# A change to a kernel

A Trainium2 kernel in Tile. Each change is traced through the code before it is run; then its result is given, and at the end why.

## The reference

~~~python
import jax, jax.numpy as jnp
from jax import lax
import numpy as np
D_MODEL = 1024
BATCH = 1
SEQ = 1024
DEPTH = 1
PLE_DIM = 256
EPS = 1e-6
GMLP_WIDTH = 1024
GMLP_GROUPS = 4
GMLP_GROUP_DIM = GMLP_WIDTH // GMLP_GROUPS
GMLP_CHUNK = 128
HGRN_HEADS = 8
HGRN_KEY_DIM = 128
HGRN_VAL_DIM = 128
HGRN_FORGET_WIDTH = HGRN_HEADS * HGRN_KEY_DIM
HGRN_WIDTH = HGRN_HEADS * HGRN_VAL_DIM
HGRN_CHUNK = 32
COL_SIZES = (GMLP_WIDTH, GMLP_WIDTH, GMLP_WIDTH, HGRN_FORGET_WIDTH, HGRN_FORGET_WIDTH, HGRN_WIDTH, HGRN_WIDTH, D_MODEL, D_MODEL)
IN_COLS = sum(COL_SIZES)
SPLIT_POINTS = tuple(int(c) for c in np.cumsum(COL_SIZES)[:-1])
kernel_name = "hybrid_gmlp_hgrn2_gated_block"
def rms_norm(x, g):
    xf = x.astype(jnp.float32)
    y = xf * lax.rsqrt(jnp.mean(xf * xf, axis=-1, keepdims=True) + EPS)
    return (y * g.astype(jnp.float32)).astype(x.dtype)
def layer_norm(x, g, b):
    xf = x.astype(jnp.float32)
    mu = jnp.mean(xf, axis=-1, keepdims=True)
    xc = xf - mu
    y = xc * lax.rsqrt(jnp.mean(xc * xc, axis=-1, keepdims=True) + EPS)
    return (y * g.astype(jnp.float32) + b.astype(jnp.float32)).astype(x.dtype)
def gmlp_spatial_gating(u, v, ln_g, ln_b, w_s, b_s):
    bsz, t, _ = u.shape
    n = t // GMLP_CHUNK
    v = layer_norm(v, ln_g, ln_b)
    v = v.reshape(bsz, n, GMLP_CHUNK, GMLP_GROUPS, GMLP_GROUP_DIM)
    causal = jnp.tril(jnp.ones((GMLP_CHUNK, GMLP_CHUNK), dtype=bool))
    w = jnp.where(causal[None], w_s, jnp.zeros_like(w_s))
    v = jnp.einsum('gts,bnsgc->bntgc', w, v) + b_s.T[:, :, None]
    return u * v.reshape(bsz, t, GMLP_WIDTH)
def hgrn2_chunked(q, k, g, v):
    bsz, t = q.shape[:2]
    n = t // HGRN_CHUNK
    def to_chunks(a):
        return a.reshape(bsz, n, HGRN_CHUNK, HGRN_HEADS, a.shape[-1]).transpose(1, 0, 3, 2, 4)
    qc, kc, gc, vc = to_chunks(q), to_chunks(k), to_chunks(g), to_chunks(v)
    causal = jnp.tril(jnp.ones((HGRN_CHUNK, HGRN_CHUNK), dtype=bool))[:, :, None]
    def step(state, inp):
        qb, kb, gb, vb = inp
        cum = jnp.cumsum(gb, axis=2)
        o_inter = jnp.einsum('bhtd,bhdv->bhtv', qb * jnp.exp(cum), state)
        diff = cum[:, :, :, None, :] - cum[:, :, None, :, :]
        decay = jnp.exp(jnp.where(causal, diff, -jnp.inf))
        scores = jnp.einsum('bhtd,bhsd,bhtsd->bhts', qb, kb, decay)
        o = o_inter + jnp.einsum('bhts,bhsv->bhtv', scores, vb)
        last = cum[:, :, -1:, :]
        state = jnp.exp(last[:, :, 0, :])[..., None] * state + jnp.einsum('bhsd,bhsv->bhdv', kb * jnp.exp(last - cum), vb)
        return state, o
    s0 = jnp.zeros((bsz, HGRN_HEADS, HGRN_KEY_DIM, HGRN_VAL_DIM), jnp.float32)
    _, o = lax.scan(step, s0, (qc, kc, gc, vc))
    return o.transpose(1, 0, 3, 2, 4).reshape(bsz, t, HGRN_HEADS, HGRN_VAL_DIM)
def setup_inputs(seed: int = 0) -> dict:
    key = jax.random.key(seed)
    ks = jax.random.split(key, 20)
    f32 = jnp.float32
    def nrm(k, shape, scale):
        return jax.random.normal(k, shape, f32) * scale
    return {
        "x": nrm(ks[0], (BATCH, SEQ, D_MODEL), 1.0),
        "p": nrm(ks[1], (DEPTH, BATCH, SEQ, PLE_DIM), 1.0),
        "w_in": nrm(ks[2], (DEPTH, D_MODEL, IN_COLS), D_MODEL ** -0.5),
        "gmlp_ln_g": 1.0 + nrm(ks[3], (DEPTH, GMLP_WIDTH), 0.05),
        "gmlp_ln_b": nrm(ks[4], (DEPTH, GMLP_WIDTH), 0.02),
        "gmlp_w_s": nrm(ks[5], (DEPTH, GMLP_GROUPS, GMLP_CHUNK, GMLP_CHUNK), 0.5 * GMLP_CHUNK ** -0.5),
        "gmlp_b_s": 1.0 + nrm(ks[6], (DEPTH, GMLP_GROUPS, GMLP_CHUNK), 0.05),
        "hgrn_lb_logits": nrm(ks[7], (DEPTH + 1, HGRN_FORGET_WIDTH), 0.5),
        "hgrn_norm_g": 1.0 + nrm(ks[8], (DEPTH, HGRN_HEADS, HGRN_VAL_DIM), 0.05),
        "w_branch_a": nrm(ks[9], (DEPTH, GMLP_WIDTH, D_MODEL), GMLP_WIDTH ** -0.5),
        "w_branch_b": nrm(ks[10], (DEPTH, HGRN_WIDTH, D_MODEL), HGRN_WIDTH ** -0.5),
        "w_out": nrm(ks[11], (DEPTH, D_MODEL, D_MODEL), D_MODEL ** -0.5),
        "g_pre": 1.0 + nrm(ks[12], (DEPTH, D_MODEL), 0.05),
        "g_post": 1.0 + nrm(ks[13], (DEPTH, D_MODEL), 0.05),
        "w_ple": nrm(ks[14], (DEPTH, PLE_DIM, D_MODEL), PLE_DIM ** -0.5),
        "w_ple_gate": nrm(ks[15], (DEPTH, D_MODEL, D_MODEL), D_MODEL ** -0.5),
        "b_ple_gate": nrm(ks[16], (DEPTH, D_MODEL), 0.02),
        "g_ple": 1.0 + nrm(ks[17], (DEPTH, D_MODEL), 0.05),
    }
def reference(x, p, w_in, gmlp_ln_g, gmlp_ln_b, gmlp_w_s, gmlp_b_s, hgrn_lb_logits, hgrn_norm_g,
              w_branch_a, w_branch_b, w_out, g_pre, g_post, w_ple, w_ple_gate, b_ple_gate, g_ple):
    bsz, t, _ = x.shape
    lower_bounds = jnp.cumsum(jax.nn.softmax(hgrn_lb_logits.astype(jnp.float32), axis=0), axis=0)
    for i in range(DEPTH):
        h = rms_norm(x, g_pre[i])
        proj = h @ w_in[i]
        u, v, z_a, q, f, inp, z_b, a_a, a_b = jnp.split(proj, SPLIT_POINTS, axis=-1)
        y_a = gmlp_spatial_gating(jax.nn.gelu(u, approximate=False), jax.nn.gelu(v, approximate=False),
                                  gmlp_ln_g[i], gmlp_ln_b[i], gmlp_w_s[i], gmlp_b_s[i])
        y_a = (y_a * jax.nn.silu(z_a)) @ w_branch_a[i]
        lb = lower_bounds[i]
        forget = lb + (1.0 - lb) * jax.nn.sigmoid(f.astype(jnp.float32))
        k_in = (1.0 - forget).reshape(bsz, t, HGRN_HEADS, HGRN_KEY_DIM)
        log_f = jnp.log(forget).reshape(bsz, t, HGRN_HEADS, HGRN_KEY_DIM)
        q_h = (jax.nn.silu(q.astype(jnp.float32)) * (HGRN_KEY_DIM ** -0.5)).reshape(bsz, t, HGRN_HEADS, HGRN_KEY_DIM)
        v_h = inp.astype(jnp.float32).reshape(bsz, t, HGRN_HEADS, HGRN_VAL_DIM)
        o = hgrn2_chunked(q_h, k_in, log_f, v_h)
        o = rms_norm(o, hgrn_norm_g[i]).reshape(bsz, t, HGRN_WIDTH).astype(x.dtype)
        y_b = (o * jax.nn.silu(z_b)) @ w_branch_b[i]
        merged = jax.nn.sigmoid(a_a) * y_a + jax.nn.sigmoid(a_b) * y_b
        x = x + rms_norm(merged @ w_out[i], g_post[i])
        e = p[i].astype(x.dtype) @ w_ple[i]
        gate = jax.nn.sigmoid(x @ w_ple_gate[i] + b_ple_gate[i])
        x = x + rms_norm(e * gate, g_ple[i])
    return x
_first_inputs = setup_inputs
def setup_inputs(seed=0):
    import zlib
    import numpy as np
    out = dict(_first_inputs(seed))
    spreads = {}
    factors = {}
    for name, (base, spread) in spreads.items():
        noise = np.random.default_rng([zlib.crc32(name.encode()), seed]).standard_normal(out[name].shape)
        drawn = base * np.exp(spread * noise) if base else spread * noise
        out[name] = __import__('jax').numpy.asarray(drawn.astype(out[name].dtype))
    for name, factor in factors.items():
        out[name] = (out[name] * factor).astype(out[name].dtype)
    return out
_narrow_inputs = setup_inputs
def setup_inputs(seed=0):
    out = dict(_narrow_inputs(seed))
    wider = {'gmlp_ln_g': 12.0, 'gmlp_ln_b': 12.0, 'gmlp_b_s': 3.9, 'b_ple_gate': 12.0}
    for name, times in wider.items():
        mean = out[name].mean()
        out[name] = (mean + times * (out[name] - mean)).astype(out[name].dtype)
    return out
_drawn_inputs = setup_inputs
def setup_inputs(seed=0):
    import zlib
    import numpy as np
    out = dict(_drawn_inputs(seed))
    spreads = {}
    factors = {}
    for name, (base, spread) in spreads.items():
        noise = np.random.default_rng([zlib.crc32(name.encode()), seed]).standard_normal(out[name].shape)
        drawn = base * np.exp(spread * noise) if base else spread * noise
        out[name] = __import__('jax').numpy.asarray(drawn.astype(out[name].dtype))
    for name, factor in factors.items():
        out[name] = (out[name] * factor).astype(out[name].dtype)
    return out
~~~

## The kernel

This version passes the check below. Parts that the changes do not touch are left out, as marked.

~~~python
from contextlib import ExitStack
import concourse.bass as bass
import concourse.tile as tile
from concourse import mybir
from concourse.masks import make_identity
from concourse._compat import with_exitstack
F32 = mybir.dt.float32
F32R = mybir.dt.float32r
I32 = mybir.dt.int32
U8 = mybir.dt.uint8
AF = mybir.ActivationFunctionType
ALU = mybir.AluOpType
AX = mybir.AxisListType
P = 128
T = 1024
D = 1024
NK = D // P
NT = T // P
NH = 8
# ... lines 20 to 27 stand in the diff
QSCALE = 128.0 ** -0.5
COL_U, COL_V, COL_ZA, COL_Q, COL_F, COL_I, COL_ZB, COL_AA, COL_AB = range(0, 9 * 1024, 1024)
@with_exitstack
def hybrid_block(
    ctx: ExitStack,
    tc: tile.TileContext,
# ... lines 34 to 37 left out
    gmlp_ln_b: bass.AP,
    gmlp_w_s: bass.AP,
    gmlp_b_s: bass.AP,
# ... lines 41 to 52 left out
):
# ... lines 54 to 56 left out
    w_ple, w_ple_gate, gmlp_w_s = w_ple[0], w_ple_gate[0], gmlp_w_s[0]
    def pool(name, **kw):
        stack = ExitStack()
        return stack, stack.enter_context(tc.tile_pool(name=name, **kw))
    base = ctx.enter_context(tc.tile_pool(name="base", bufs=1))
    dram = ctx.enter_context(tc.tile_pool(name="dram", bufs=1, space=bass.MemoryType.DRAM))
    psd = ctx.enter_context(tc.tile_pool(name="psd", bufs=4, space=bass.MemoryType.PSUM))
    pss = ctx.enter_context(tc.tile_pool(name="pss", bufs=4, space=bass.MemoryType.PSUM))
    wst, wp = pool("wp", bufs=2)
    b_sp = [dram.tile([P, T], F32, name=f"b_sp{j}") for j in range(8)]
    ga_sp = [dram.tile([P, T], F32, name=f"ga_sp{j}") for j in range(8)]
    bf_sp = [dram.tile([P, 2, T], F32, name=f"bf_sp{j}") for j in range(4)]
    v_sp = [dram.tile([P, 8, P], F32, name=f"v_sp{j}") for j in range(8)]
    f_sp = [dram.tile([P, T], F32, name=f"f_sp{j}") for j in range(8)]
# ... lines 71 to 77 stand in the diff
    wo_sp = {n: dram.tile([P, 4, 512], F32, name=f"wo_{n}") for n in ("t1", "t2", "t3", "t4")}
    e_sp = [dram.tile([P, 2, D], F32, name=f"e_sp{t}") for t in range(NT // 2)]
    gb_sp = [dram.tile([P, T], F32, name=f"gb_sp{j}") for j in range(8)]
    ident = base.tile([P, P], F32, name="ident")
    cst, cp = pool("consts", bufs=1)
    sst, sp = pool("setup", bufs=1)
# ... lines 84 to 91 left out
    def small():
        return pss.tile([P, 512], F32, tag="small", name="small")
    for _ in range(WARM):
        wps = small()
        nc.tensor.matmul(out=wps, lhsT=warm[:, 0:P], rhs=warm, start=True, stop=True)
    def transpose(o, i):
        n = i.shape[0]
        nc.tensor.transpose(out=o, in_=i, identity=ident[:n, :n])
    def rsqrt(pl, v, n, tag):
# ... lines 101 to 103 left out
        nc.vector.tensor_scalar(out=y.bitcast(I32), in0=v.bitcast(I32), scalar1=-0.5,
                                scalar2=float(0x5F3759DF), op0=ALU.mult, op1=ALU.add)
        nc.vector.tensor_scalar(out=vh, in0=v, scalar1=-0.5, scalar2=None, op0=ALU.mult)
        for _ in range(3):
# ... lines 108 to 112 left out
            nc.vector.scalar_tensor_tensor(out=y, in0=a, scalar=1.5, in1=y, op0=ALU.add, op1=ALU.mult)
        return y
    def rms_scale(pl, ssq, n, width, tag):
        v = pl.tile([P, n], F32, tag=f"{tag}m", name=f"{tag}m")
        nc.vector.tensor_scalar(out=v, in0=ssq, scalar1=1.0 / width, scalar2=EPS, op0=ALU.mult, op1=ALU.add)
        return rsqrt(pl, v, n, tag)
    def split(hi, lo, src):
        nc.scalar.copy(out=hi, in_=src)
        nc.vector.tensor_tensor(out=lo, in0=src, in1=hi.bitcast(F32), op=ALU.subtract)
    def split_dve(hi, lo, src):
        nc.vector.tensor_copy(out=hi, in_=src)
        nc.vector.tensor_tensor(out=lo, in0=src, in1=hi.bitcast(F32), op=ALU.subtract)
    def weight_load(src):
        raw = wp.tile([P, NK, P], F32, tag="raw", name="raw", bufs=RAWS)
        nc.sync.dma_start(out=raw, in_=src.rearrange("(k p) c -> p k c", p=P))
        return raw
    def unit(k):
        return [wp.tile([P, 512], F32R, tag=n, name=n, bufs=UNITS).rearrange("p (k c) -> p k c", k=k)
                for n in ("hi", "lo")]
    def weight_split(raw, splitter):
        parts = []
        for kh in range(2):
            parts.append(unit(4))
            splitter(*parts[-1], raw[:, 4 * kh:4 * kh + 4, :])
        return (lambda k: parts[k // 4][0][:, k % 4, :]), (lambda k: parts[k // 4][1][:, k % 4, :])
    def weights(src):
        return weight_split(weight_load(src), split)
    def accumulate(ps, w, act, parts):
# ... lines 141 to 159 left out
    def wide_load(w, kh, c0, pl=None, tag="raw"):
        raw = (pl or wp).tile([P, 4, 256], F32, tag=tag, name=tag, bufs=RAWS)
        nc.sync.dma_start(out=raw, in_=w[kh * 512:(kh + 1) * 512, c0:c0 + 256].rearrange("(k p) c -> p k c", p=P))
        return raw
    def units_of(a, splitter):
        parts = []
# ... lines 166 to 170 left out
        (ah, al), (hi, lo) = lhs, rhs
# ... lines 172 to 186 left out
    qg = cp.tile([P, NH], F32, name="qg")
# ... lines 188 to 190 left out
    ones = cp.tile([P, P], F32, name="ones")
    mask0 = cp.tile([P, 8, 16], U8, name="mask0")
    masks = {(H, d): cp.tile([P, 64 * (4 - d)], U8, name=f"mask{H}_{d}") for H in (2, 8) for d in (1, 2, 3)}
    dmask = cp.tile([P, 8, 32], U8, name="dmask")
# ... lines 195 to 197 left out
    for tp in range(4):
        nc.sync.dma_start(out=pins[:, 2 * tp:2 * tp + 2, :],
                          in_=p[tp * 256:(tp + 1) * 256, :].rearrange("(t p) c -> p t c", p=P))
        if tp % 3 == 0:
            s = slice(tp // 3 * 512, tp // 3 * 512 + 512)
            raw = wp.tile([P, 2, 512], F32, tag="raw", name="raw", bufs=RAWS)
            nc.sync.dma_start(out=raw, in_=w_ple[:, s].rearrange("(k p) c -> p k c", p=P))
            split(*(a[:, :, s] for a in wple), raw)
        pt = small()
# ... lines 207 to 229 left out
    for quarter in range(4):
# ... lines 231 to 235 left out
        if quarter < 2:
            raw = wide_load(w_in, quarter, COL_I)
        ssq = sp.tile([P, 2], F32, name=f"ssq{quarter}")
        for i, t in enumerate(ts):
            sq = sp.tile([P, D], F32, tag="sq", name="sq")
# ... lines 241 to 247 left out
        for kp in range(NK // 2):
            pt = small()
# ... lines 250 to 252 left out
            for i in range(2):
                k = 2 * kp + i
                hi, lo = (a(k, q0, 256) for a in hT)
                src = pt[:, i * 256:(i + 1) * 256]
# ... lines 257 to 261 left out
    rows = kp.tile([32, P], F32, name="rows")
# ... lines 263 to 302 left out
    for H in (2, 8):
# ... lines 304 to 314 left out
    def run(steps):
        for _ in steps:
            pass
# ... lines 318 to 336 left out
        nc.scalar.copy(out=r, in_=ps)
# ... lines 338 to 357 left out
    def token_pair(w0, c0, b, sink):
# ... lines 359 to 382 left out
        def result(i, half, banks, kept, own=False):
# ... lines 384 to 391 left out
        s1 = combine(a[0, 1], a[1, 1], ALU.add, room("S"))
        prod(last, a[1, 0], b["b21"])
        result(0, 0, last, p1)
        s2 = combine(s1, a[0, 0], ALU.subtract, room("S2"))
        prod(chain, s2, b["t2"], True)
        u2 = keep(chain)
        prod(b5, s1, b["t1"])
        s3 = combine(a[0, 0], a[0, 1], ALU.subtract, s1)
        prod(chain, s3, b["t3"], True)
        u3 = keep(chain)
        s4 = combine(a[1, 0], s2, ALU.subtract, s2)
        prod(b4, a[1, 1], b["t4"])
        result(1, 1, b5, u3, True)
        prod(b5, s4, b["b22"], True)
# ... lines 406 to 408 left out
    sust, su = pool("sums", bufs=1)
    def join_tile(tag="q", bufs=4):
        return su.tile([P, 512], F32, tag=tag, name=tag, bufs=bufs)
    t4 = []
    def join(b, k):
        o = join_tile()
        nc.vector.tensor_tensor(out=o, in0=b[0][:, k, :].bitcast(F32), in1=b[1][:, k, :].bitcast(F32), op=ALU.add)
        return o
    def sums(k):
        b12, t1 = join(blk[0, 1], k), join(blk[0, 0], k)
        nc.vector.tensor_tensor(out=t1, in0=b12, in1=t1, op=ALU.subtract)
        split(t_blk[0][0][:, k, :], t_blk[0][1][:, k, :], t1)
        t2 = join(blk[1, 1], k)
        nc.vector.tensor_tensor(out=b12, in0=t2, in1=b12, op=ALU.subtract)
        split(t_blk[2][0][:, k, :], t_blk[2][1][:, k, :], b12)
        nc.vector.tensor_tensor(out=t2, in0=t2, in1=t1, op=ALU.subtract)
        split(t_blk[1][0][:, k, :], t_blk[1][1][:, k, :], t2)
        t4.append(join_tile("t4", 4))
        b21 = join(blk[1, 0], k)
        nc.vector.tensor_tensor(out=t4[k], in0=b21, in1=t2, op=ALU.subtract)
# ... lines 429 to 434 left out
    t4_blk = slot(xp, "x01", [P, 4, 512], "t3")
    for k in range(4):
        split(t4_blk[0][:, k, :], t4_blk[1][:, k, :], t4[k])
    sust.close()
    h_blocks = {"b11": blk[0, 0], "b21": blk[1, 0], "b22": blk[1, 1], "t4": t4_blk,
                "t1": t_blk[0], "t2": t_blk[1], "t3": t_blk[2]}
    token_pair(COL_I, 512, h_blocks, to_heads)
    wst2, wk = pool("w_out_sums", bufs=1)
    for k in range(4):
# ... lines 444 to 449 left out
        for n, t in (("t1", t12[:, 0]), ("t2", t12[:, 1]), ("t3", t34[:, 0]), ("t4", t34[:, 1])):
            nc.gpsimd.dma_start(out=wo_sp[n][:, k, :], in_=t)
    def gelu_norm(c0, g, r):
        nc.scalar.activation(out=r, in_=r, func=AF.Gelu)
        to_norm(c0, g, r)
    token_pair(COL_V, 0, h_blocks, gelu_norm)
    wst2.close()
    kst, kp = pool("sp_setup", bufs=1)
# ... lines 458 to 464 stand in the diff
    nc.vector.tensor_copy(out=wT.rearrange("p g t -> p (g t)"), in_=pw)
    nc.gpsimd.affine_select(out=wT, in_=wT, pattern=[[0, 4], [1, P]], compare_op=ALU.is_ge,
                            fill=0.0, base=0, channel_multiplier=-1)
    nc.gpsimd.dma_start(out=wT_sp, in_=wT)
# ... lines 469 to 476 stand in the diff
    for half in range(2):
        pb = small()
        for i in range(4):
            j = 4 * half + i
            g = j // 2
            nc.tensor.matmul(out=pb[:, i * P:(i + 1) * P], lhsT=lnb[:, j * P:(j + 1) * P],
                             rhs=rs[:, g * P:(g + 1) * P], start=True, stop=False)
            nc.tensor.matmul(out=pb[:, i * P:(i + 1) * P], lhsT=ones[0:1, :],
                             rhs=bs[:, g * P:(g + 1) * P], start=False, stop=True)
# ... lines 486 to 490 left out
    var = tk.tile([P, 8], F32, name="var")
    for n in range(8):
        nc.vector.bn_aggr(out=mv[:, n, :], in_=stats[:, n, :, :])
    nc.vector.tensor_scalar(out=var, in0=mv[:, :, 1], scalar1=EPS, scalar2=None, op0=ALU.add)
    nc.vector.tensor_copy(out=rv, in_=rsqrt(tk, var, 8, "ln"))
# ... lines 496 to 521 stand in the diff
                     lambda a: a.rearrange("p (b two) -> p b two", two=2)[:, :, 1])
        nc.vector.tensor_tensor(out=pairs0, in0=even(K), in1=odd(Qp), op=ALU.mult)
        yield
        def pair_level(l, G):
            H = 1 << l
            nb = 64 // H
            n = T // (2 * H)
            qv = Qp.rearrange("p (b two h) -> p b two h", two=2, h=H)
            kv = K.rearrange("p (b two h) -> p b two h", two=2, h=H)
            gv = G.rearrange("p (b two) -> p b two", two=2)
            if l:
                pl = small()
                for c in range(8):
                    for b in range(nb):
# ... lines 536 to 557 stand in the diff
            gv = G.rearrange("p (b j) -> p b j", j=4)
            X = gp.tile([P, n, 6, H], F32, tag="X", name="X")
            W = gp.tile([P, n, 2], F32, tag="W", name="W")
            Gn = gp.tile([P, n], F32, tag=f"Gq{H}", name=f"Gq{H}")
            def g(j, w=1):
                return gv[:, :, j:j + w].broadcast_to([P, n, H]) if w == 1 else \
                    gv[:, :, j:j + w].unsqueeze(3).broadcast_to([P, n, w, H])
            nc.scalar.copy(out=X[:, :, 0:3, :], in_=qv[:, :, 1:4, :])
            nc.vector.tensor_tensor(out=X[:, :, 3:5, :], in0=qv[:, :, 2:4, :], in1=g(1, 2), op=ALU.mult)
            nc.vector.tensor_tensor(out=X[:, :, 5, :], in0=X[:, :, 4, :], in1=g(1), op=ALU.mult)
            yield
            w = 8 // H
            pl = small()[:, 0:384]
            for c in range(8):
                for b in range(4):
                    i = 4 * c + b
# ... lines 574 to 579 stand in the diff
            nc.vector.tensor_tensor(out=Gn, in0=gv[:, :, 0], in1=W[:, :, 0], op=ALU.mult)
            yield
            plv = pl.rearrange("p (b j h) -> p b j h", j=6, h=H)
            nv = near.rearrange("p c (b j h) -> p (c b) j h", j=4, h=H)
            for d, j0 in ((1, 0), (2, 3), (3, 5)):
                nc.vector.copy_predicated(
# ... lines 586 to 645 stand in the diff
            o = po[c // 4][:, (c % 4) * P:(c % 4 + 1) * P]
# ... lines 647 to 673 stand in the diff
        return w.rearrange("(k two p) c -> two p k c", two=2, p=P)
    def product(o, a, b, onto=False):
        wh, wl = unit(4)
        split(wh, wl, a)
        for k in range(4):
            for i, (w, x_) in enumerate(((wh, b[1]), (wh, b[0]), (wl, b[0]))):
# ... lines 680 to 684 left out
    def keep(src):
        o = quarter_tile()
        nc.scalar.copy(out=o, in_=src)
        return o
    def pair(a11, a21, a12, a22, b, post, out=None, mid=None):
        chain, b4, b5, last = (big() for _ in range(4))
        def sum_tile(tag):
            return pp.tile([P, 4, P], F32, tag=tag, name=tag, bufs=1)
        def result(i, half, x_, y, room):
            o = out(i, half) if out else room
            nc.vector.tensor_tensor(out=o, in0=x_, in1=y, op=ALU.add)
            post(i, half, o)
        product(chain, a11, b["b11"])
        p1 = keep(chain)
        yield
        s1 = combine(a21, a22, ALU.add, sum_tile("S"))
        product(b4, a22, b["t4"])
        yield
        if mid:
            mid()
        s2 = combine(s1, a11, ALU.subtract, sum_tile("S2"))
        product(chain, s2, b["t2"], True)
        u2 = keep(chain)
        yield
        product(b5, s1, b["t1"])
        yield
        s3 = combine(a11, a21, ALU.subtract, s1)
        product(chain, s3, b["t3"], True)
        u3 = keep(chain)
        yield
        s4 = combine(a12, s2, ALU.subtract, s2)
        product(last, a12, b["b21"])
        result(1, 1, b5, u3, quarter_tile())
        yield
        product(b5, s4, b["b22"], True)
# ... lines 720 to 722 left out
        yield
    def weight_pair(w, c0, b, post):
        yield from weight_product(pair_load(w, c0), b, post)
    def pair_load(w, c0):
        r = []
        for half in w:
            r.append(wp.tile([P, 4, 256], F32, tag="raw", name="raw", bufs=RAWS))
# ... lines 730 to 735 left out
    def fill(tag, src, shape, name):
        b = slot(*at(tag), shape, name)
        n = shape[1] // 2
        for k in (0, n):
            raw = wp.tile([P, n, shape[2]], F32, tag="raw", name="raw", bufs=RAWS)
            nc.sync.dma_start(out=raw, in_=src[:, k:k + n, :])
            split(*(a[:, k:k + n, :] for a in b), raw)
        return b
    h_blocks = {"b11": blk[0, 0], "b21": blk[1, 0], "b22": blk[1, 1], "t4": t4_blk,
                "t1": t_blk[0], "t2": t_blk[1], "t3": t_blk[2]}
    w_in_halves = row_halves(w_in)
    def reload(src, half):
        o = quarter_tile()
        nc.sync.dma_start(out=o, in_=src[:, half * 512:(half + 1) * 512])
        return o
    def stored(dst, half, q):
        nc.gpsimd.dma_start(out=dst[:, half * 512:(half + 1) * 512], in_=q)
    def projection(kind, jp):
        def forget(i, half, q):
            h = 2 * jp + i
            nc.scalar.activation(out=q, in_=q, func=AF.Sigmoid)
            nc.scalar.activation(out=q, in_=q, func=AF.Identity, scale=oml[:, h:h + 1], bias=lb[:, h:h + 1])
            stored(f_sp[h], half, q)
        def query(i, half, q):
            nc.scalar.activation(out=q, in_=q, func=AF.Silu)
            stored(q_sp[2 * jp + i], half, q)
        def gate_of(dst):
            def post(i, half, q):
                nc.scalar.activation(out=q, in_=q, func=AF.Sigmoid)
                stored(dst[2 * jp + i], half, q)
            return post
        def unit_u(i, half, q):
            nc.scalar.activation(out=q, in_=q, func=AF.Gelu)
            stored(u_sp[2 * jp + i], half, q)
        def mix_b(i, half, q):
            nc.scalar.activation(out=q, in_=q, func=AF.Silu)
            nc.vector.tensor_tensor(out=q, in0=q, in1=reload(b_sp[2 * jp + i], half), op=ALU.mult)
# ... lines 773 to 779 stand in the diff
            vt = v.rearrange("p (n t) -> p n t", n=4)
            nc.sync.dma_start(out=vt, in_=vn_sp[jp][:, 4 * half:4 * half + 4, i * P:(i + 1) * P])
            for n in range(4):
                nc.scalar.activation(out=vt[:, n, :], in_=vt[:, n, :], func=AF.Identity,
                                     scale=rv[:, 4 * half + n:4 * half + n + 1], bias=mu_r[:, 4 * half + n:4 * half + n + 1])
            nc.scalar.activation(out=q, in_=q, func=AF.Silu)
            pt = small()
            for n in range(4):
                nc.tensor.matmul(out=pt[:, n * P:(n + 1) * P], lhsT=vt[:, n, :], rhs=wT_j, start=True, stop=True)
            nc.vector.scalar_tensor_tensor(out=vt, in0=pt.rearrange("p (n t) -> p n t", n=4), scalar=ln_g[:, j:j + 1],
                                           in1=badd_j[:, i, :].unsqueeze(1).broadcast_to([P, 4, P]),
                                           op0=ALU.mult, op1=ALU.add)
            nc.vector.tensor_tensor(out=q, in0=q, in1=v, op=ALU.mult)
# ... lines 793 to 809 stand in the diff
            nc.sync.dma_start(out=badd_j, in_=badd_sp[:, 2 * jp:2 * jp + 2, :])
        c0, post = {"F": (COL_F, forget), "Q": (COL_Q, query), "U": (COL_U, unit_u), "ZA": (COL_ZA, mix_a),
                    "ZB": (COL_ZB, mix_b), "AA": (COL_AA, gate_of(ga_sp)), "AB": (COL_AB, gate_of(gb_sp))}[kind]
        return weight_pair(w_in_halves, c0 + jp * 256, h_blocks, post)
    order = ("F0 Q0 U0 ZA0 F1 Q1 U1 ZA1 U2 ZA2 F2 Q2 ZB0 U3 ZA3 F3 Q3 AA0 ZB1 AA1 AA2 AA3 ZB2 AB0 AB1 AB2 ZB3 AB3").split()
# ... lines 815 to 851 stand in the diff
    for n, tag in (("b11", "x00"), ("t4", "x01"), ("t2", "t1"), ("t1", "t0"), ("t3", "t2"), ("b21", "x10"), ("b22", "x11")):
        if n in PARTED:
            a_blocks[n] = slot(*at(tag), [P, 4, 512], f"a_{n}")
            for part, src in zip(a_blocks[n], af_parts[n]):
                nc.sync.dma_start(out=part.bitcast(F32), in_=src)
        else:
            a_blocks[n] = fill(tag, af_sp[n], [P, 4, 512], f"a_{n}")
    mst, mp = pool("merged", bufs=1)
# ... lines 860 to 864 left out
    for jp in range(4):
        def post_a(i, half, q):
            j = 2 * jp + i
            nc.vector.tensor_tensor(out=merged(j, half), in0=pairs_of(q), in1=pairs_of(reload(ga_sp[j], half)),
                                    op=ALU.mult)
        if jp:
            first = pair_load(row_parity(w_branch_a), jp * 256)
        run(weight_product(first, a_blocks, post_a))
    first = weight_load(cols(w_branch_b, 0, 0))
    B = [fill(tag, bf_sp[k], [P, 2, T], f"B{k}") for k, tag in enumerate(("x00", "x01", "t1", "t0"))]
# ... lines 875 to 878 left out
    for j in range(8):
        py = dense_tile()
        w = weight_split(first, split)
        for parts in ((((0, 512),), ((512, 512),)) if j == 7 else (((0, 512), (512, 512)),)):
            accumulate(py, w, (B_part(0), B_part(1)), parts)
        if j < 7:
            first = weight_load(cols(w_branch_b, 0, j + 1))
        if j < 3:
            n, tag = (("b11", "t2"), ("t4", "x10"), ("t2", "x11"))[j]
            o_blocks[n] = fill(tag, wo_sp[n] if j else wo[0][:, :, 0:512], [P, 4, 512], f"wo_{n}")
        for half in range(2):
            q = reload(gb_sp[j], half)
            nc.vector.tensor_tensor(out=q, in0=py[half], in1=q, op=ALU.mult)
            nc.vector.tensor_tensor(out=merged(j, half), in0=pairs_of(q), in1=merged(j, half), op=ALU.add)
    def rest_of_blocks():
        for n, tag, src in (("t1", "x00", wo_sp["t1"]), ("t3", "x01", wo_sp["t3"]),
                            ("b21", "t1", wo[1][:, :, 0:512]), ("b22", "t0", wo[1][:, :, 512:1024])):
            o_blocks[n] = fill(tag, src, [P, 4, 512], f"wo_{n}")
    op = pp
    x1 = [mt[t // 4][:, t // 2 % 2, :, :].rearrange("p k t -> p (k t)")[:, t % 2 * D:(t % 2 + 1) * D] for t in range(NT)]
    gpo = mp.tile([P, D], F32, name="gpo")
    nc.sync.dma_start(out=gpo, in_=g_post.partition_broadcast(P)[:, 0, :])
    def sum_squares(src, tag):
# ... lines 902 to 908 stand in the diff
    def x1_norm(t):
        xt = [reload(x[t * P:(t + 1) * P, :], half) for half in range(2)]
        r = rms_scale(op, sum_squares(x1[t], "po"), 1, D, "post")
        nc.vector.scalar_tensor_tensor(out=x1[t], in0=x1[t], scalar=r[:, 0:1], in1=gpo, op0=ALU.mult, op1=ALU.mult)
        for half in range(2):
            s = x1[t][:, half * 512:(half + 1) * 512]
            nc.vector.tensor_tensor(out=s, in0=s, in1=xt[half], op=ALU.add)
    def x1T(t):
        tag = ("x01h", "x01l", "t1h", "t1l")[t % 4]
        parts = at(tag)[0].tile([P, 2, 8, P], F32R, tag=tag, name="x1T")
        for g in range(2):
            pt = small()
            for i in range(4):
                k = 4 * g + i
                transpose(pt[:, i * P:(i + 1) * P], x1[t][:, k * P:(k + 1) * P])
            split(*(parts[:, n, 4 * g:4 * g + 4, :] for n in range(2)), pt.rearrange("p (k t) -> p k t", k=4))
        return parts
    for tp in range(4):
        m = mt[tp // 2][:, tp % 2, :, :]
        run(pair(m[:, 0:4, 0:P], m[:, 0:4, P:2 * P], m[:, 4:8, 0:P], m[:, 4:8, P:2 * P], o_blocks,
# ... lines 929 to 931 left out
        if tp == 3:
            wg = []
            for k, tag in enumerate(("t2", "x10", "x11", "x00")):
                wg.append(fill(tag, w_ple_gate[2 * k * P:(2 * k + 2) * P, :].rearrange("(k p) c -> p k c", p=P),
# ... lines 936 to 941 left out
    gpl, bbc = ([quarter_tile() for _ in range(2)] for _ in range(2))
    for h in range(2):
        s = slice(h * 512, (h + 1) * 512)
        nc.sync.dma_start(out=bbc[h], in_=b_ple_gate.partition_broadcast(P)[:, 0, s])
        nc.sync.dma_start(out=gpl[h], in_=g_ple.partition_broadcast(P)[:, 0, s])
    def gate(parts, t, pieces):
        ps = dense_tile() if len(pieces) == 2 else None
        out = []
        for c0, n in pieces:
            o = ps[c0 // 512] if ps is not None else small()[:, 0:n]
            for k in range(NK):
                wh, wl = (a[:, k % 2, c0:c0 + n] for a in wg[k // 2])
                nc.tensor.matmul(out=o, lhsT=parts[:, 1, k, :], rhs=wh, start=(k == 0), stop=False)
                nc.tensor.matmul(out=o, lhsT=parts[:, 0, k, :], rhs=wl, start=False, stop=False)
                nc.tensor.matmul(out=o, lhsT=parts[:, 0, k, :], rhs=wh, start=False, stop=(k == NK - 1))
            out.append(o)
        return out
    xT.append(x1T(1))
    for t in range(NT):
# ... lines 961 to 964 left out
        if t + 2 < NT:
            xT.append(x1T(t + 2))
        e, gt = (wp.tile([P, D], F32, tag="raw", name="gt", bufs=RAWS) for _ in range(2))
        nc.sync.dma_start(out=e, in_=e_sp[t // 2][:, t % 2, :])
        s2 = op.tile([P, 3], F32, tag="pl2", name="pl2", bufs=2)
        ssq = op.tile([P, 1], F32, tag="pl1", name="pl1", bufs=2)
        for i, (c0, n) in enumerate(pieces):
            s = slice(c0, c0 + n)
            row = slice(c0 % 512, c0 % 512 + n)
# ... lines 974 to 980 stand in the diff
        r = rms_scale(op, ssq, 1, D, "ple")
        for h in range(2):
            s = slice(h * 512, (h + 1) * 512)
            nc.vector.scalar_tensor_tensor(out=x1[t][:, s], in0=gt[:, s], scalar=r[:, 0:1], in1=x1[t][:, s],
                                           op0=ALU.mult, op1=ALU.add)
# ... lines 986 to 992 left out
_INS = ['x', 'p', 'w_in', 'gmlp_ln_g', 'gmlp_ln_b', 'gmlp_w_s', 'gmlp_b_s', 'hgrn_lb_logits', 'hgrn_norm_g',
        'w_branch_a', 'w_branch_b', 'w_out', 'g_pre', 'g_post', 'w_ple', 'w_ple_gate', 'b_ple_gate', 'g_ple']
_OUTS = [((1, 1024, 1024), 'float32')]
def kernel(**inputs):
# ... lines 997 to 999 left out
    from concourse import mybir as _mybir
    from concourse.bass_utils import run_bass_kernel_spmd as _run
    nc = _bacc.Bacc("TRN2", target_bir_lowering=False, num_devices=1)
    arrays, args = {}, []
    for name in _INS:
        a = _np.ascontiguousarray(inputs[name])
        arrays[f"in_{name}_dram"] = a
        args.append(nc.dram_tensor(f"in_{name}_dram", a.shape, _mybir.dt.from_np(a.dtype), kind="ExternalInput").ap())
    for i, (shape, dtype) in enumerate(_OUTS):
        dt = _mybir.dt.from_np(_np.dtype(dtype))
        args.append(nc.dram_tensor(f"out_{i}_dram", shape, dt, kind="ExternalOutput").ap())
# ... lines 1011 to 1014 left out
~~~

## The check

Each version is built for the chip and then run in the instruction-level simulator with its race detector on. The run must end, and the outputs must be finite and agree with the reference within bounds. A version can fail by a data race, a semaphore race, a deadlock, NaN or inf, wrong values, a read of memory that it has not written, or a refusal by the build. The simulator fills memory that was never written with NaN and refuses most reads of bytes that still belong to an earlier tile. Tile gives a tile its slot at its first write; tiles of one tag take their slots in the order in which the code first writes them, while other ready work may be reordered; a deadlock over slots is found when the kernel is built.

## Change 1, to the kernel above

~~~diff
--- before.py
+++ after.py
@@ -20,8 +20,7 @@
 RAWS = 3
 UNITS = 5
 QS = 8
-HEAD_RATE = 1.62
-PART_RATE = 1.3
+QX = 2
 PARTED = ("b11", "t2", "t3", "b22")
 WARM = 4
 EPS = 1e-6
@@ -71,7 +70,7 @@
     q_sp = [dram.tile([P, T], F32, name=f"q_sp{j}") for j in range(8)]
     u_sp = [dram.tile([P, T], F32, name=f"u_sp{j}") for j in range(8)]
     vn_sp = [dram.tile([P, 8, 256], F32, name=f"vn_sp{j}") for j in range(4)]
-    af_sp = {n: dram.tile([P, 4, 512], F32, name=f"af_{n}") for n in ("b11", "b21", "b22", "t1", "t2", "t3", "t4")}
+    af_sp = {n: dram.tile([P, 4, 512], F32, name=f"af_{n}") for n in ("b21", "t1", "t4")}
     af_parts = {n: [dram.tile([P, 4, 512], F32, name=f"af_{n}{m}") for m in "hl"] for n in PARTED}
     wT_sp = dram.tile([P, 4, P], F32, name="wT_sp")
     badd_sp = dram.tile([P, 8, P], F32, name="badd_sp")
@@ -458,7 +457,7 @@
     wT = kp.tile([P, 4, P], F32, name="wT")
     badd = kp.tile([P, 8, P], F32, name="badd")
     ws = kp.tile([P, 4, P], F32, name="ws")
-    nc.sync.dma_start(out=ws, in_=gmlp_w_s.rearrange("g t s -> t g s"))
+    nc.gpsimd.dma_start(out=ws, in_=gmlp_w_s.rearrange("g t s -> t g s"))
     pw = small()
     for g in range(4):
         transpose(pw[:, g * P:(g + 1) * P], ws[:, g, :])
@@ -469,8 +468,8 @@
     lnb = kp.tile([1, D], F32, name="lnb")
     bs = kp.tile([1, 512], F32, name="bs")
     rs = kp.tile([1, 512], F32, name="rs")
-    nc.sync.dma_start(out=lnb, in_=gmlp_ln_b)
-    nc.sync.dma_start(out=bs, in_=gmlp_b_s.rearrange("o g t -> o (g t)"))
+    nc.gpsimd.dma_start(out=lnb, in_=gmlp_ln_b)
+    nc.gpsimd.dma_start(out=bs, in_=gmlp_b_s.rearrange("o g t -> o (g t)"))
     pr = small()
     nc.tensor.matmul(out=pr[0:1, :], lhsT=ones[:, 0:1], rhs=wT.rearrange("p g t -> p (g t)"), start=True, stop=True)
     nc.vector.tensor_copy(out=rs, in_=pr[0:1, :])
@@ -496,26 +495,34 @@
     nc.vector.scalar_tensor_tensor(out=mu_r, in0=mv[:, :, 0], scalar=-1.0, in1=rv, op0=ALU.mult, op1=ALU.mult)
     tst.close()
     pst, pp = pool("posts", bufs=1)
-    def quarter_tile(tag="q", bufs=QS):
-        return pp.tile([P, 512], F32, tag=tag, name=tag, bufs=bufs)
+    rooms = [0, []]
+    def quarter_tile(dtype=F32):
+        rooms[0] += 1
+        if rooms[1] and rooms[0] % 5 == 0:
+            return rooms[1][0].tile([P, 512], dtype, tag="qx", name="qx", bufs=QX)
+        return pp.tile([P, 512], dtype, tag="q", name="q", bufs=QS)
     gst, gp = pool("hgrn", bufs=1)
+    rooms[1].append(gp)
     sc = gp.tile([P, 8, P], F32, name="sc")
     near = gp.tile([P, 8, 32], F32, name="near")
     for x_ in (sc, near):
         nc.gpsimd.memset(x_, 0.0)
+    pending = []
+    def load_head(h):
+        r = []
+        for tag, src in (("F", f_sp[h]), ("Q", q_sp[h])):
+            r.append(gp.tile([P, T], F32, tag=tag, name=tag))
+            nc.sync.dma_start(out=r[-1], in_=src)
+        return r
     def head(h):
-        F, Q = (gp.tile([P, T], F32, tag=n, name=n) for n in "FQ")
-        V = gp.tile([P, 8, P], F32, tag="V", name="V")
-        for t, src in ((F, f_sp[h]), (Q, q_sp[h]), (V, v_sp[h])):
-            nc.sync.dma_start(out=t, in_=src)
-        yield
+        F, Q = load_head(h)
         K = gp.tile([P, T], F32, tag="K", name="K")
         Qp = gp.tile([P, T], F32, tag="Qp", name="Qp")
         nc.scalar.activation(out=K, in_=F, func=AF.Copy, bias=1.0, scale=-1.0)
         nc.vector.tensor_tensor(out=Qp, in0=Q, in1=F, op=ALU.mult)
-        yield
+        while pending:
+            pending.pop()()
         nc.vector.tensor_tensor(out=Q, in0=Q, in1=K, op=ALU.mult)
-        yield
         early = gp.tile([P, 8, P], F32, tag="st", name="early").rearrange("p c d -> p (c d)")
         pairs0 = early[:, 0:512]
         even, odd = (lambda a: a.rearrange("p (b two) -> p b two", two=2)[:, :, 0],
@@ -536,22 +543,20 @@
                         s0 = c * P + 2 * H * b
                         nc.tensor.matmul(out=pl[2 * H * b:2 * H * b + H, c * H:(c + 1) * H], lhsT=K[:, s0:s0 + H],
                                          rhs=Qp[:, s0 + H:s0 + 2 * H], start=True, stop=True)
+                yield
                 for b in range(nb):
                     s0 = 2 * H * b
                     nc.scalar.copy(out=sc[s0:s0 + H, :, s0 + H:s0 + 2 * H],
                                    in_=pl[s0:s0 + H, 0:8 * H].rearrange("p (c t) -> p c t", c=8))
-                yield
             nc.vector.tensor_tensor(out=qv[:, :, 1, :], in0=qv[:, :, 1, :],
                                     in1=gv[:, :, 0].unsqueeze(2).broadcast_to([P, n, H]), op=ALU.mult)
-            if not l:
-                yield
             nc.vector.tensor_tensor(out=kv[:, :, 0, :], in0=kv[:, :, 0, :],
                                     in1=gv[:, :, 1].unsqueeze(2).broadcast_to([P, n, H]), op=ALU.mult)
             Gn = gp.tile([P, n], F32, tag=f"G{l}", name=f"G{l}") if l else early[:, 512:1024]
             nc.vector.tensor_tensor(out=Gn, in0=gv[:, :, 0], in1=gv[:, :, 1], op=ALU.mult)
             yield
             return Gn
-        def quad_level(H, G):
+        def quad_level(H, G, more=None, then=None):
             n = T // (4 * H)
             qv = Qp.rearrange("p (b j h) -> p b j h", j=4, h=H)
             kv = K.rearrange("p (b j h) -> p b j h", j=4, h=H)
@@ -574,6 +579,8 @@
                     nc.tensor.matmul(out=pl[32 * b:32 * b + 32, c * 48:(c + 1) * 48], lhsT=K[:, i * 32:(i + 1) * 32],
                                      rhs=X[:, i * w:(i + 1) * w, :, :].rearrange("p b j h -> p (b j h)"),
                                      start=True, stop=True)
+            if more:
+                more()
             nc.vector.tensor_tensor(out=qv[:, :, 1, :], in0=qv[:, :, 1, :], in1=g(0), op=ALU.mult)
             nc.vector.tensor_tensor(out=W[:, :, 1], in0=gv[:, :, 2], in1=gv[:, :, 3], op=ALU.mult)
             nc.vector.tensor_tensor(out=W[:, :, 0], in0=gv[:, :, 1], in1=W[:, :, 1], op=ALU.mult)
@@ -586,60 +593,59 @@
                     out=nv[:, :, d:4, :].rearrange("p b j h -> p b (j h)"),
                     mask=masks[H, d].rearrange("p (b x) -> p b x", b=8 * w),
                     data=plv[:, :, j0:j0 + 4 - d, :].rearrange("p b j h -> p b (j h)"))
-            yield
+            if then:
+                then()
             nc.vector.tensor_tensor(out=qv[:, :, 2, :], in0=X[:, :, 3, :], in1=g(0), op=ALU.mult)
             nc.vector.tensor_tensor(out=qv[:, :, 3, :], in0=X[:, :, 5, :], in1=g(0), op=ALU.mult)
-            yield
             nc.vector.tensor_tensor(out=kv[:, :, 0:2, :], in0=kv[:, :, 0:2, :],
                                     in1=W.unsqueeze(3).broadcast_to([P, n, 2, H]), op=ALU.mult)
             nc.vector.tensor_tensor(out=kv[:, :, 2, :], in0=kv[:, :, 2, :], in1=g(3), op=ALU.mult)
             yield
             return Gn
         G = yield from pair_level(0, F)
-        G = yield from quad_level(2, G)
-        pd = small()
-        for b in range(4):
-            rows = slice(32 * b, 32 * b + 32)
-            nc.tensor.matmul(out=pd[rows, 0:256], lhsT=ones[:, 0:32],
-                             rhs=Q.rearrange("p (c b t) -> p c b t", c=8, b=4)[:, :, b, :], start=True, stop=True)
-            nc.tensor.matmul(out=pd[rows, 256:384], lhsT=ones[:, 0:32],
-                             rhs=pairs0.rearrange("p (c b t) -> p c b t", c=8, b=4)[:, :, b, :], start=True, stop=True)
-        yield
-        nc.vector.copy_predicated(out=near.rearrange("p c (t two) -> p c t two", two=2)[:, :, :, 1], mask=mask0,
-                                  data=pd[:, 256:384].rearrange("p (c t) -> p c t", c=8))
-        nc.vector.copy_predicated(out=near, mask=dmask, data=pd[:, 0:256].rearrange("p (c t) -> p c t", c=8))
-        yield
-        G = yield from quad_level(8, G)
-        for b in range(4):
-            rows = slice(32 * b, 32 * b + 32)
-            nc.scalar.copy(out=sc[rows, :, 32 * b:32 * b + 32], in_=near[rows])
+        V = gp.tile([P, 8, P], F32, tag="F", name="V")
+        nc.sync.dma_start(out=V, in_=v_sp[h])
+        pd = []
+        def diagonals():
+            pd.append(small())
+            for b in range(4):
+                rows = slice(32 * b, 32 * b + 32)
+                nc.tensor.matmul(out=pd[0][rows, 0:256], lhsT=ones[:, 0:32],
+                                 rhs=Q.rearrange("p (c b t) -> p c b t", c=8, b=4)[:, :, b, :], start=True, stop=True)
+                nc.tensor.matmul(out=pd[0][rows, 256:384], lhsT=ones[:, 0:32],
+                                 rhs=pairs0.rearrange("p (c b t) -> p c b t", c=8, b=4)[:, :, b, :], start=True, stop=True)
+        def diagonals_in():
+            nc.vector.copy_predicated(out=near.rearrange("p c (t two) -> p c t two", two=2)[:, :, :, 1], mask=mask0,
+                                      data=pd[0][:, 256:384].rearrange("p (c t) -> p c t", c=8))
+            nc.vector.copy_predicated(out=near, mask=dmask, data=pd[0][:, 0:256].rearrange("p (c t) -> p c t", c=8))
+        def near_in():
+            for b in range(4):
+                rows = slice(32 * b, 32 * b + 32)
+                nc.scalar.copy(out=sc[rows, :, 32 * b:32 * b + 32], in_=near[rows])
+        G = yield from quad_level(2, G, diagonals, diagonals_in)
+        G = yield from quad_level(8, G, None, near_in)
         G = yield from pair_level(5, G)
         G = yield from pair_level(6, G)
         Kt = gp.tile([P, 8, P], F32, tag="Q", name="Kt")
+        pt = [small(), small()]
+        for c in range(8):
+            transpose(pt[c // 4][:, c % 4 * P:(c % 4 + 1) * P], K[:, c * P:(c + 1) * P])
+        yield
         for g in range(2):
-            pt = small()
-            for i in range(4):
-                c = 4 * g + i
-                transpose(pt[:, i * P:(i + 1) * P], K[:, c * P:(c + 1) * P])
-            nc.scalar.copy(out=Kt[:, 4 * g:4 * g + 4, :].rearrange("p c d -> p (c d)"), in_=pt)
+            nc.scalar.copy(out=Kt[:, 4 * g:4 * g + 4, :].rearrange("p c d -> p (c d)"), in_=pt[g])
         yield
         st = gp.tile([P, 8, P], F32, tag="st", name="st")
-        for g in range(2):
-            pu = small()
-            n = 4 if g == 0 else 3
-            for i in range(n):
-                nc.tensor.matmul(out=pu[:, i * P:(i + 1) * P], lhsT=Kt[:, 4 * g + i, :], rhs=V[:, 4 * g + i, :],
-                                 start=True, stop=True)
-            yield
-            for i in range(n):
-                c = 4 * g + i
-                if c == 0:
-                    nc.vector.tensor_copy(out=st[:, 0, :], in_=pu[:, 0:P])
-                else:
-                    nc.vector.scalar_tensor_tensor(out=st[:, c, :], in0=st[:, c - 1, :], scalar=G[:, c:c + 1],
-                                                   in1=pu[:, i * P:(i + 1) * P], op0=ALU.mult, op1=ALU.add)
-            yield
-        oN = gp.tile([P, 8, P], F32, tag="K", name="oN")
+        pu = [small(), small()]
+        for c in range(7):
+            nc.tensor.matmul(out=pu[c // 4][:, c % 4 * P:(c % 4 + 1) * P], lhsT=Kt[:, c, :], rhs=V[:, c, :],
+                             start=True, stop=True)
+        yield
+        nc.vector.tensor_copy(out=st[:, 0, :], in_=pu[0][:, 0:P])
+        for c in range(1, 7):
+            nc.vector.scalar_tensor_tensor(out=st[:, c, :], in0=st[:, c - 1, :], scalar=G[:, c:c + 1],
+                                           in1=pu[c // 4][:, c % 4 * P:(c % 4 + 1) * P], op0=ALU.mult, op1=ALU.add)
+        yield
+        oN = gp.tile([P, 8, P], F32, tag="X", name="oN")
         ossq = gp.tile([P, 8], F32, tag="ossq", name="ossq")
         po = [small(), small()]
         for c in range(8):
@@ -647,27 +653,27 @@
             nc.tensor.matmul(out=o, lhsT=sc[:, c, :], rhs=V[:, c, :], start=True, stop=(c == 0))
             if c:
                 nc.tensor.matmul(out=o, lhsT=Qp[:, c * P:(c + 1) * P], rhs=st[:, c - 1, :], start=False, stop=True)
-            if c == 3:
-                yield
+        yield
         for g in range(2):
             nc.scalar.activation(out=oN[:, 4 * g:4 * g + 4, :].rearrange("p c v -> p (c v)"), in_=po[g],
                                  func=AF.Square)
         yield
         nc.vector.tensor_reduce(out=ossq, in_=oN, axis=AX.X, op=ALU.add)
         r = rms_scale(gp, ossq, 8, P / QSCALE ** 2, "on")
-        yield
         for g in range(2):
             nc.vector.tensor_tensor(out=oN[:, 4 * g:4 * g + 4, :], in0=po[g].rearrange("p (c v) -> p c v", c=4),
                                     in1=r[:, 4 * g:4 * g + 4].unsqueeze(2).broadcast_to([P, 4, P]), op=ALU.mult)
         yield
-        z = gp.tile([P, T], F32, tag="F", name="z")
-        for g in range(2):
-            pt = small()
-            for i in range(4):
-                transpose(pt[:, i * P:(i + 1) * P], oN[:, 4 * g + i, :])
-            nc.scalar.activation(out=z[:, g * 512:(g + 1) * 512], in_=pt, func=AF.Copy, scale=qg[:, h:h + 1])
-        nc.gpsimd.dma_start(out=b_sp[h], in_=z)
-        yield
+        pt = [small(), small()]
+        for c in range(8):
+            transpose(pt[c // 4][:, c % 4 * P:(c % 4 + 1) * P], oN[:, c, :])
+        yield
+        def finish():
+            z = gp.tile([P, T], F32, tag="st", name="z")
+            for g in range(2):
+                nc.scalar.activation(out=z[:, g * 512:(g + 1) * 512], in_=pt[g], func=AF.Copy, scale=qg[:, h:h + 1])
+            nc.gpsimd.dma_start(out=b_sp[h], in_=z)
+        pending.append(finish)
     def row_halves(w):
         return w.rearrange("(two k p) c -> two p k c", two=2, p=P)
     def row_parity(w):
@@ -773,7 +779,14 @@
             nc.gpsimd.dma_start(out=bf_sp[jp][:, i, half * 512:(half + 1) * 512], in_=q)
         ya = {}
         def spill(n, t):
-            nc.gpsimd.dma_start(out=af_sp[n][:, jp, :], in_=t)
+            if n not in PARTED:
+                nc.gpsimd.dma_start(out=af_sp[n][:, jp, :], in_=t)
+                return
+            hi = quarter_tile(F32R)
+            nc.scalar.copy(out=hi, in_=t)
+            nc.vector.tensor_tensor(out=t.bitcast(F32R), in0=t, in1=hi.bitcast(F32), op=ALU.subtract)
+            nc.gpsimd.dma_start(out=af_parts[n][0][:, jp, :], in_=hi.bitcast(F32))
+            nc.gpsimd.dma_start(out=af_parts[n][1][:, jp, :], in_=t)
         def mix_a(i, half, q):
             j = 2 * jp + i
             v = quarter_tile()
@@ -793,17 +806,14 @@
             y = ya[i, half] = reload(u_sp[j], half)
             nc.vector.tensor_tensor(out=y, in0=y, in1=q, op=ALU.mult)
             if (i, half) != (0, 1):
-                spill(f"b{i + 1}{half + 1}", y)
                 return
             t1 = quarter_tile()
             sum_t1(nc.vector, t1, ya[0, 0], y)
-            spill("t1", t1)
             sum_t3(nc.vector, y, y, ya[1, 1])
-            spill("t3", y)
             t2, t4_ = quarter_tile(), quarter_tile()
             sum_t24(nc.vector, t2, t4_, ya[1, 0], ya[1, 1], t1)
-            spill("t2", t2)
-            spill("t4", t4_)
+            for n, t in (("t1", t1), ("b21", ya[1, 0]), ("t4", t4_), ("b11", ya[0, 0]), ("t3", y), ("t2", t2), ("b22", ya[1, 1])):
+                spill(n, t)
         if kind == "ZA":
             wT_j, badd_j = (pp.tile(shape, F32, tag=n, name=n) for n, shape in (("wTj", [P, P]), ("baddj", [P, 2, P])))
             nc.sync.dma_start(out=wT_j, in_=wT_sp[:, jp, :])
@@ -815,37 +825,15 @@
     def all_heads():
         for h in range(NH):
             yield from head(h)
-    def parted():
-        todo = [(n, k) for n in PARTED for k in (0, 2)]
-        raws = []
-        for i in range(len(todo) + 1):
-            if i < len(todo):
-                n, k = todo[i]
-                raws.append(gp.tile([P, 2, 512], F32, tag="FQ"[i % 2], name="raw"))
-                nc.sync.dma_start(out=raws[i], in_=af_sp[n][:, k:k + 2, :])
-                yield
-            if i:
-                n, k = todo[i - 1]
-                parts = [gp.tile([P, 2, 512], F32R, tag=t, name=t) for t in (("K", "Qp"), ("V", "st"))[i % 2]]
-                split(*parts, raws[i - 1])
-                yield
-                for a, dst in zip(parts, af_parts[n]):
-                    nc.gpsimd.dma_start(out=dst[:, k:k + 2, :], in_=a.bitcast(F32))
-                yield
-    credit = 0.0
     side = all_heads()
     for n, name in enumerate(order):
-        if n == 25:
-            assert next(side, 0) == 0
-            side = parted()
         for _ in projection(name[:-1], int(name[-1])):
-            if n < 2:
-                continue
-            credit += HEAD_RATE if n < 25 else PART_RATE
-            while credit >= 1:
-                credit -= 1
+            if n > 1:
                 next(side, 0)
-    run(side)
+    assert next(side, 0) == 0
+    while pending:
+        pending.pop()()
+    rooms[1].clear()
     gst.close()
     first = pair_load(row_parity(w_branch_a), 0)
     a_blocks = {}
@@ -902,7 +890,7 @@
         s2 = op.tile([P, 2], F32, tag=f"{tag}2", name=f"{tag}2", bufs=2)
         ssq = op.tile([P, 1], F32, tag=f"{tag}1", name=f"{tag}1", bufs=2)
         for h in range(2):
-            sq = quarter_tile("s", 1)
+            sq = quarter_tile()
             nc.scalar.activation(out=sq, in_=src[:, h * 512:(h + 1) * 512], func=AF.Square, accum_out=s2[:, h:h + 1])
         nc.vector.tensor_tensor(out=ssq, in0=s2[:, 0:1], in1=s2[:, 1:2], op=ALU.add)
         return ssq
@@ -974,7 +962,7 @@
             nc.vector.tensor_tensor(out=gt[:, s], in0=pg[i], in1=bbc[c0 // 512][:, row], op=ALU.add)
             nc.scalar.activation(out=gt[:, s], in_=gt[:, s], func=AF.Sigmoid)
             nc.vector.tensor_tensor(out=gt[:, s], in0=gt[:, s], in1=e[:, s], op=ALU.mult)
-            sq = quarter_tile("s", 1)
+            sq = quarter_tile()
             nc.scalar.activation(out=sq[:, 0:n], in_=gt[:, s], func=AF.Square, accum_out=s2[:, i:i + 1])
             nc.vector.tensor_tensor(out=gt[:, s], in0=gt[:, s], in1=gpl[c0 // 512][:, row], op=ALU.mult)
         nc.vector.tensor_reduce(out=ssq, in_=s2[:, 0:len(pieces)], axis=AX.X, op=ALU.add)
~~~

### Trace

**Step 1. The hunks in order.**
- Constants: `HEAD_RATE` and `PART_RATE` go, `QX = 2` comes.
- `af_sp` keeps only b21, t1 and t4. `af_parts` is unchanged.
- The loads of `ws`, `lnb` and `bs` move from sync to gpsimd.
- `quarter_tile(dtype)` sends every fifth call to tag `qx` in `gp`. `load_head` and the `pending` list are new. V moves to tag F, oN to tag X and z to tag st.
- - `pair_level` and `quad_level` have fewer or moved yields, and `quad_level` gains callbacks `more` and `then`.
- The diagonal matmuls, near copies, Kt, pu, po and pt are regrouped over pairs of `small()` tiles.
- The final copy to `b_sp[h]` moves into `finish`, which is appended to `pending`.
- `spill` writes hi/lo parts for PARTED names, and `mix_a` spills everything at its end.
- The driver loses `parted()` and the credits. It takes one `next(side, 0)` per projection step, then asserts, drains `pending` and clears `rooms`.
- `sq` tiles use the common quarter tag.

**Step 2. The moved loads.** `ws`, `lnb` and `bs` are F32 on both sides, so the gpsimd queue performs no cast and no transpose. Their consumers are tracked through tiles. Legal.

**Step 3. Does any reader of `af_sp` meet a removed key?** `spill` tests `if n not in PARTED`, so it indexes `af_sp` only with b21, t1 and t4. The later loop takes `af_parts[n]` for b11, t2, t3 and b22, and `fill(... af_sp[n] ...)` for the rest. The final list in `mix_a` spills t1, b21, t4, b11, t3, t2 and b22, all seven names, each with its slice `[:, jp, :]` for jp 0 to 3. Every part is written in full. The in-place `t.bitcast(F32R)` subtraction reads t before overwriting the same elements one by one, and the hi copy precedes it in the code. Closed.

**Step 4. Yields of one head.** Is the assertion met? By hand:
- after `pairs0`: 1
- `pair_level(0)`: 1, the last yield only, so 2
- `quad_level` twice: after X, after Gn, at the end, so 8
- `pair_level` 5 and 6: after the matmuls and at the end, so 12
- Kt: after the transposes and after the copies, so 14
- pu and st: 16
- po, Square, norm, final transposes: 20

`pending.append(finish)` follows yield 20, so it runs on the next resumption. Eight heads give 160 yields.

`pair` prints yields after chain, b4, u2, b5, u3 and result(1,1), plus the last one: 7. Lines 720 to 722 and 730 to 735 are left out. With 7 per projection, n = 2 to 27 gives 26 × 7 = 182 calls. The generator ends on call 161, so `assert next(side, 0) == 0` holds.

**Step 5. Head inputs.** Head h starts on call 20h + 1.
- Head 0: n = 2, after F0 and Q0.
- Head 2: call 41, n = 2 + 40 // 7 = 7, after F1 and Q1 (n = 4, 5).
- Head 4: call 81, n = 13, after F2 and Q2 (10, 11).
- Head 6: call 121, n = 19, after F3 and Q3 (15, 16).

The writes of `f_sp` and `q_sp` precede their reads in each case.

**Step 6. Head outputs.** Who writes `b_sp[h]`, and when, against `reload(b_sp[2 * jp + i], half)` in `mix_b`? The only write is `nc.gpsimd.dma_start(out=b_sp[h], in_=z)` inside `finish`. It is emitted by `while pending: pending.pop()()`, which stands in two places: inside `head`, after the Qp product, and after the whole loop over `order`.
- ZB0 is n = 12 and reads heads 0 and 1. Head 1's finish runs when head 2 starts, on call 41, n = 7. Written first.
- ZB1 is n = 18 and reads heads 2 and 3. Head 3's finish runs on call 81, n = 13. Written first.
- ZB2 is n = 22 and reads heads 4 and 5. Head 5's finish runs on call 121, n = 19. Written first.
- ZB3 is n = 26 and reads heads 6 and 7. Head 6's finish runs when head 7 starts, on call 141, n = 22. Head 7's has no head 8 behind it.

Call 161 (160 // 7 = 22, n = 24) appends head 7's `finish` and ends the generator. `all_heads` is only `for h in range(NH): yield from head(h)`, with no drain. Every later `next(side, 0)` returns 0 and touches nothing.

At n = 26, with jp = 3 and i = 1, `mix_b` emits `reload(b_sp[7], half)` for both halves. The drain that writes `b_sp[7]` comes after n = 27.

**Step 7. Could that depend on the yield count?** If the unseen lines hold more yields per pair, head 7 ends earlier, but its `finish` still waits for the post-loop drain. If there were fewer, it would end later. In all cases the drain is emitted after ZB3. Dependencies follow the order in which accesses are traced, so the later write is at most ordered behind the read. It cannot feed it. `b_sp[7]` is its own DRAM tile, named `b_sp7`, with no earlier writer in the printed code. The read meets bytes that were never written.

**Step 8. Remaining places: tags.** V in tag F waits for the last F readers, K's copy, Qp's product and `G=F` in `pair_level(0)`, all emitted before it. oN takes 4 KiB in X's 6 KiB slot. X's last reads are in `quad_level(8)`. z in tag st follows st's po matmuls, and the next head's `early` comes after the drain. No cycle appears.

**Step 9. PSUM.** pt of the last transposes is held over one yield into the next head, two of four `small` slots. A `mix_a` between them can use the others. po and pt together make four, and po's readers are emitted before pt. This closes.

**Step 10. Callbacks and `qx`.** `diagonals` reads Q and pairs0, which is complete. `diagonals_in` writes `near` after the level-2 copies, as before in effect, and `near_in` follows the level-8 copies. A `qx` tile kept long (a `ya` entry) leaves the second slot free for the next fifth call. A full count needs lines 720 to 722, so no finding rests here.

**Step 11. Weighing.** The forecast is a failure certain on every schedule: the ZB3 projection loads `b_sp[7]` before anything has written it, since head 7's `finish` is deferred past the loop. It should show as a read of unwritten memory. A NaN in the output, or a complaint over slots at build, is the less likely first form.

Verdict before the run: it reads memory that it has not written, or goes out of bounds (chance of passing: 4 in 100).

### Result

The version produced NaN or inf.

~~~text
NonfiniteError: b_sp7_76 has 65536 nan elements, 100%
~~~

## Trying a fix

Step 6 found this fault. The message's `b_sp7` is the tile `mix_b` reloads for ZB3, and 65536 elements are 128 × 512, one `reload` half, all NaN. Head 7's `finish` must be emitted when `all_heads` ends, before n = 26.

~~~diff
--- before.py
+++ after.py
@@ -826,4 +826,6 @@
         for h in range(NH):
             yield from head(h)
+        while pending:
+            pending.pop()()
     side = all_heads()
     for n, name in enumerate(order):
~~~

Call 161 now emits head 7's `finish` at n = 24, so the store to `b_sp[7]` is traced before ZB3 reloads it at n = 26. The drain uses the same `pt` and `st` tiles as earlier heads, adds no space or yield, and frees two `small` slots sooner. The assertion still meets an ended generator. The remaining risk is a second fault in later phases that the NaN hid. Chance of passing: 88 in 100.

The patched version passed the check.

The run confirms that `finish` for head 7, drained in `all_heads`, is stored before ZB3 loads it; the patched version was not run on a chip. This cures the fault and gives up nothing of the change; the drain after the loop finds `pending` empty. "must be emitted when `all_heads` ends" is too strict: any drain after call 161 and before that reload would serve. Placing call 161 at n = 24 rests on left-out lines.

## Why change 1 failed

The rule is that, outside a run-time loop, a load is supplied only by a store traced before it: dependencies follow the order in which the code emits the accesses, so a later store is at most held behind the read. Before the change, z and its store stood inside `head`, and `assert next(side, 0) == 0` at n = 25 showed every head finished before ZB3.

A chip would be harmed too (not run): stale DRAM bytes would enter the product. This follows from the code.

The trace in hindsight. The forecast was right about the failure and its cause, and step 6 decided it. Step 11 ranked the forms wrongly: "A NaN in the output, or a complaint over slots at build, is the less likely first form", yet the message reports NaN, and it names the loaded tile `b_sp7`, not an output. Step 1 says that the diagonal matmuls, near copies, Kt, pu, po and pt were regrouped over pairs of `small()` tiles. The diagonal matmuls still take one `small()` tile, the near copies take none, and po was already a pair. Recounted and sound: 20 yields per head, 160 in all, and, at 7 per pair, 182 calls with call 161 at n = 24. The 7 relies on lines left out, though step 7 rightly shows that the fault does not depend on it. The count of `qx` slots left open in step 10 also rests on left-out lines; the patched version keeps those tiles and passed the check.

To carry over. When a change defers a producer's last store to the start of the next iteration, check who runs it for the last iteration, and whether that drain is emitted before the first reader of that store.
